# Batched matmul, hand-synchronised pipeline: the last store and the closing store waits move out of the critical section

A Trainium2 kernel in Tile, reviewed for correctness before it was run.

## The reference

~~~python
import numpy as np
def setup_inputs():
    batch, m, k, n = 16, 512, 512, 512
    return {
        "a": np.random.randn(batch, k, m).astype(np.float32),
        "b": np.random.randn(batch, k, n).astype(np.float32),
    }
def reference(a: np.ndarray, b: np.ndarray) -> np.ndarray:
    return np.matmul(a.transpose(0, 2, 1), b).astype(np.float32)
import numpy as _np_drawn
_drawn = setup_inputs
def setup_inputs():
    _np_drawn.random.seed(125490926)
    return _drawn()
~~~

## The kernel before

This version passed the check below.

~~~python
from contextlib import ExitStack
import concourse.bass as bass
import concourse.tile as tile
from concourse import bass_utils, mybir
from concourse._compat import with_exitstack
@with_exitstack
def kernel_body(
    ctx: ExitStack,
    tc: tile.TileContext,
    a: bass.AP,
    b: bass.AP,
    out: bass.AP,
):
    nc = tc.nc
    P = 128
    batch, K, M = a.shape
    _, _, N = b.shape
    KO = K // P
    MO = M // P
    f32 = mybir.dt.float32
    bf = mybir.dt.bfloat16
    a_v = a.rearrange("bat (ki ko) m -> bat ki ko m", ko=KO)
    b_v = b.rearrange("bat (ki ko) n -> bat ki ko n", ko=KO)
    out_v = out.rearrange("bat (mi mo) n -> bat mi mo n", mo=MO)
    LAG = 6
    NL = 5
    NB = 2
    NO = LAG + 2
    H = MO // 2
    pool = ctx.enter_context(tc.tile_pool(name="sb", bufs=1))
    psum = ctx.enter_context(tc.tile_pool(name="ps", bufs=1, space=bass.MemoryType.PSUM))
    a_ts = [pool.tile([P, KO, M], f32, name=f"a{j}") for j in range(NL)]
    b_ts = [pool.tile([P, KO, N], f32, name=f"b{j}") for j in range(NL)]
    abf_ts = [pool.tile([P, KO, M], bf, name=f"abf{j}") for j in range(NB)]
    bbf_ts = [pool.tile([P, KO, N], bf, name=f"bbf{j}") for j in range(NB)]
    o_ts = [pool.tile([P, MO, N], f32, name=f"o{j}") for j in range(NO)]
    ps_ts = [psum.tile([P, 2, N], f32, name=f"ps{j}") for j in range(NB * H)]
    s_a = [tc.alloc_semaphore(f"s_a{j}") for j in range(NL)]
    s_b = [tc.alloc_semaphore(f"s_b{j}") for j in range(NL)]
    s_o = [tc.alloc_semaphore(f"s_o{j}") for j in range(NO)]
    s_acast = tc.alloc_semaphore("s_acast")
    s_bcast = tc.alloc_semaphore("s_bcast")
    s_mm = tc.alloc_semaphore("s_mm")
    s_ev0 = tc.alloc_semaphore("s_ev0")
    s_ev1 = tc.alloc_semaphore("s_ev1")
    with tc.tile_critical(no_gpsimd_drain=True):
        def load(i):
            j = i % NL
            if i >= NL:
                nc.sync.wait_ge(s_acast, i - NL + 2)
            nc.sync.dma_start(a_ts[j][:], a_v[i]).then_inc(s_a[j], 16)
            nc.sync.dma_start(b_ts[j][:], b_v[i]).then_inc(s_b[j], 16)
        def store(i):
            nc.sync.wait_ge(s_ev1, i + 1)
            nc.sync.dma_start(out_v[i], o_ts[i % NO][:]).then_inc(s_o[i % NO], 16)
        for i in range(LAG):
            load(i)
        for i in range(batch):
            if i + LAG < batch:
                load(i + LAG)
            store(i)
        for j in range(NO):
            nc.sync.wait_ge(s_o[j], 16 * len(range(j, batch, NO)))
        for i in range(batch):
            n = 16 * (i // NL + 1)
            if i >= NB:
                nc.vector.wait_ge(s_mm, H * (i - NB + 1))
            nc.vector.wait_ge(s_a[i % NL], n)
            nc.vector.tensor_copy(out=abf_ts[i % NB][:], in_=a_ts[i % NL][:]).then_inc(s_acast, 1)
            nc.vector.wait_ge(s_b[i % NL], n)
            nc.vector.tensor_copy(out=bbf_ts[i % NB][:], in_=b_ts[i % NL][:]).then_inc(s_bcast, 1)
        nc.tensor.sem_inc(s_ev0, 1)
        with nc.tensor.Fori(0, batch // NB):
            for u in range(NB):
                a_m = abf_ts[u][:].rearrange("p ko (mi mo) -> p ko mo mi", mo=MO)
                nc.tensor.wait_ge(s_bcast, 1).then_inc(s_bcast, -1)
                nc.tensor.wait_ge(s_ev0, 1).then_inc(s_ev0, -1)
                for mo in range(MO):
                    for ko in range(KO):
                        mm = nc.tensor.matmul(
                            ps_ts[u * H + mo // 2][:, mo % 2, :],
                            a_m[:, ko, mo, :],
                            bbf_ts[u][:, ko, :],
                            start=(ko == 0),
                            stop=(ko == KO - 1),
                        )
                    if mo % 2:
                        mm.then_inc(s_mm, 1)
        for i in range(batch):
            if i >= NO:
                nc.scalar.wait_ge(s_o[i % NO], 16 * (i // NO))
            for h in range(H):
                nc.scalar.wait_ge(s_mm, H * i + h + 1)
                nc.scalar.copy(
                    out=o_ts[i % NO][:, 2 * h:2 * h + 2, :], in_=ps_ts[(i % NB) * H + h][:]
                ).then_inc(s_ev1 if h else s_ev0, 1)
_INS = ['a', 'b']
_OUTS = [((16, 512, 512), 'float32')]
def kernel(**inputs):
    import numpy as _np
    import concourse.bacc as _bacc
    import concourse.tile as _tile
    from concourse import mybir as _mybir
    from concourse.bass_utils import run_bass_kernel_spmd as _run
    nc = _bacc.Bacc("TRN2", target_bir_lowering=False, num_devices=1)
    arrays, args = {}, []
    for name in _INS:
        a = _np.ascontiguousarray(inputs[name])
        if a.dtype.kind in "iu":
            a = a.astype(_np.int64)
        arrays[f"in_{name}_dram"] = a
        args.append(nc.dram_tensor(f"in_{name}_dram", a.shape, _mybir.dt.from_np(a.dtype), kind="ExternalInput").ap())
    for i, (shape, dtype) in enumerate(_OUTS):
        dt = _mybir.dt.from_np(_np.dtype(dtype))
        args.append(nc.dram_tensor(f"out_{i}_dram", shape, dt, kind="ExternalOutput").ap())
    with _tile.TileContext(nc) as tc:
        kernel_body(tc, *args)
    r = _run(nc, [arrays], core_ids=[0])
    got = tuple(r.results[0][f"out_{i}_dram"] for i in range(len(_OUTS)))
    return got[0]
~~~

## The change

The kernel streams 16 batches through load, bf16 cast, matmul, PSUM evacuation and store, using hand-placed semaphores inside one critical section. This version issues the last batch's store after the critical section, so that Tile orders it behind the evacuation and its completion falls into the kernel's tail drain. The waits for the 15 earlier stores follow that last DMA, so their write receipts can overlap with it.

~~~diff
--- before.py
+++ after.py
@@ -57,11 +57,10 @@
             load(i)
         for i in range(batch):
             if i + LAG < batch:
                 load(i + LAG)
-            store(i)
-        for j in range(NO):
-            nc.sync.wait_ge(s_o[j], 16 * len(range(j, batch, NO)))
+            if i < batch - 1:
+                store(i)
         for i in range(batch):
             n = 16 * (i // NL + 1)
             if i >= NB:
                 nc.vector.wait_ge(s_mm, H * (i - NB + 1))
@@ -93,8 +92,11 @@
                 nc.scalar.wait_ge(s_mm, H * i + h + 1)
                 nc.scalar.copy(
                     out=o_ts[i % NO][:, 2 * h:2 * h + 2, :], in_=ps_ts[(i % NB) * H + h][:]
                 ).then_inc(s_ev1 if h else s_ev0, 1)
+    nc.sync.dma_start(out_v[batch - 1], o_ts[(batch - 1) % NO][:])
+    for j in range(NO):
+        nc.sync.wait_ge(s_o[j], 16 * len(range(j, batch - 1, NO)))
 _INS = ['a', 'b']
 _OUTS = [((16, 512, 512), 'float32')]
 def kernel(**inputs):
     import numpy as _np
~~~

## The check

The check is the build for the chip, then a run in the instruction-level simulator with its race detector on. The run must end, and the outputs must be finite and agree with the reference within bounds. The ways it can end:

A. it passes
B. a data race: two accesses to the same memory (SBUF, PSUM or DRAM) that nothing orders, a PSUM bank conflict among them
C. a semaphore race: a wait that different increments can meet, or an increment or clear that is not ordered with a wait and can change what the wait sees
D. deadlock or hang: instructions wait on each other for ever, whether the build finds the cycle, the simulator stops, or the run times out
E. NaN or inf turns up in an output or on the way
F. wrong values: finite, but they differ from the reference by more than the check allows
G. a read of memory that was never written or still holds another tile's data, or an access out of bounds
H. the build refuses the kernel: no space, an operand or instruction that the hardware rules do not allow, or a check of the builder such as low-precision accumulation
I. the chip stops the program with an error

## The review, before the run

**Last store against the last evacuation (least trusted).** Batch 15 uses `o_ts[7]`, written by two ScalarE copies in the critical section. The old `store(15)` was held by `nc.sync.wait_ge(s_ev1, 16)`. The sync queue now stops at `s_ev1 >= 15`, so no hand-placed semaphore orders `nc.sync.dma_start(out_v[batch - 1], o_ts[(batch - 1) % NO][:])` after those copies.

The order must come from Tile. The DMA is an ordinary Tile instruction reading a pool tile whose last writer is in the critical section. Tile should record a read-after-write dependency and wait for ScalarE's part of the section. The risk is an exit signal that does not cover completion of the last ScalarE copy, which would be a data race. Nothing in the code suggests that; the `no_gpsimd_drain` argument skips a drain only for GpSimd, which does no work here.

**Closing waits outside the section.** `nc.sync.wait_ge(s_o[j], ...)` names no tile, so it has no data dependency on the section.
- Placed before the section on the sync queue, it would block the loads for ever.
- The section comes first in program order, has no predecessors, and all its slots are free (`bufs=1`, distinct names). Priority order should issue it first.
- Moving the waits ahead of the last DMA is harmless. They need only stores 0 to 14, all issued inside the section.

A builder check against manual waits outside a critical section is possible, but no page states one.

**Counts on `s_o`.** Stores 0 to 14 remain on these semaphores. `range(j, 15, 8)` has two members for j = 0..6, giving 32, and one for j = 7, giving 16. Those are the exact totals. A leftover 32 for j = 7 would have hung; the bound was changed to `batch - 1`.

**Reuse of output tiles.** ScalarE waits for `s_o[i % NO] >= 16 * (i // NO)`, which is 16 for i = 8..15. Batch 15 therefore rewrites `o7` only after store 7 has landed. Store j+8 follows ScalarE's wait on store j through `s_ev1`, so two stores on one semaphore are never in flight together.

**Sync queue inside the section.** `load(i + LAG)` runs for i = 0..9 and is unchanged. At i = 15 neither a load nor a store is issued. Loads precede stores as before, and no wait left in the section depended on the removed one.

**Completion at the end.** The moved DMA has no `then_inc`, so Tile gives it a semaphore and its tail drain covers it. The seven `o` tiles with stores possibly in flight at section exit are not written again. The sync waits hold the tail until those stores have landed, before semaphores could be released.

**DRAM.** `out_v[15]` is a contiguous region disjoint from the other batches, so stores still in flight do not overlap it.

**Cast, matmul and PSUM.** These are unchanged. `s_mm` gains two per batch. The PE consumes one `s_bcast` and one `s_ev0` per batch, with one `s_ev0` credit seeded. The h = 1 bank pair of batch i is reused in batch i+2, after `s_ev0` from batch i+1, which ScalarE issues after its h = 1 copy of batch i. Accumulation is fp32 with `start=(ko == 0)`.

**Shapes, space and numerics.** Tiles, views and dtypes are unchanged. Per partition the tiles take 80 KiB of fp32 loads, 16 KiB of bf16 and 64 KiB of outputs, which is 160 KiB. PSUM uses four tiles of two banks, all eight. The moved store uses the same `(mi mo)` layout.

Chances: A 0.64, B 0.14, C 0.03, D 0.09, E 0.01, F 0.01, G 0.01, H 0.06, I 0.01

Forecast: A

## The result

The version deadlocked.

~~~text
DeadlockException: Deadlock detected!
  line 118, in kernel: with _tile.TileContext(nc) as tc:
~~~

## The repair

A later version passed the same check. Against the failing version:

~~~diff
--- before.py
+++ after.py
@@ -94,8 +94,9 @@
                     out=o_ts[i % NO][:, 2 * h:2 * h + 2, :], in_=ps_ts[(i % NB) * H + h][:]
                 ).then_inc(s_ev1 if h else s_ev0, 1)
     nc.sync.dma_start(out_v[batch - 1], o_ts[(batch - 1) % NO][:])
-    for j in range(NO):
-        nc.sync.wait_ge(s_o[j], 16 * len(range(j, batch - 1, NO)))
+    with tc.tile_critical(no_gpsimd_drain=True):
+        for j in range(NO):
+            nc.sync.wait_ge(s_o[j], 16 * len(range(j, batch - 1, NO)))
 _INS = ['a', 'b']
 _OUTS = [((16, 512, 512), 'float32')]
 def kernel(**inputs):
~~~

## Why

**The fault.** The change moves the store waits out of the critical section and leaves them as bare instructions:

`nc.sync.wait_ge(s_o[j], 16 * len(range(j, batch - 1, NO)))`

Outside `with tc.tile_critical(no_gpsimd_drain=True):`, Tile takes each instruction's data dependencies from the tensors it touches. These waits name no tile. Apart from the sync queue, the only link each has to the rest of the kernel is a hand-allocated semaphore, and every increment of it is issued inside the section by `nc.sync.dma_start(out_v[i], o_ts[i % NO][:]).then_inc(s_o[i % NO], 16)`.

**Code order.** The holder comes first: stores 0 to 14, issued from the sync queue inside the section. The last store follows, outside it. The waiter comes last: the eight `wait_ge` calls, also on the sync queue.

In that order the counts can be met. `range(j, 15, 8)` has two members for j = 0 to 6, so `s_o[0]` to `s_o[6]` need 32 and receive 32. It has one member for j = 7, so `s_o[7]` needs 16 and receives 16. The deadlock is therefore not a wrong total.

**A possible cycle.** No tile dependency holds the waits behind the section. If `s_o[0] >= 32` goes ahead of the section, the sync queue stops there and `load(0)` is never issued.
- `s_a[0]` stays at 0 and VectorE waits for 16.
- `s_bcast` stays at 0 and TensorE waits for 1.
- `s_mm` stays at 0 and ScalarE waits for 1.
- `s_ev1` stays at 0, and stores 0 and 8, the only sources of `s_o[0]`, sit behind the blocked wait.

The wait holds the sync queue, and the stores that would release it need that queue.

**The message.** `DeadlockException` is raised at `with _tile.TileContext(nc) as tc:`. Scheduling happens when that context exits, so this points to the build. The call to `_run` comes after it.

**The repair.** It wraps the unchanged loop in a second `with tc.tile_critical(no_gpsimd_drain=True):`. Semaphores, thresholds and engine are the same, and that version passed. The waits now sit in the construct meant for hand synchronisation, which Tile schedules as a unit. The pass shows that they are met there in the simulator run as well as accepted by the build.

The last store, `nc.sync.dma_start(out_v[batch - 1], o_ts[(batch - 1) % NO][:])`, stays outside any section in the passing version. It is not the fault, and neither are `if i < batch - 1:` or the bound `batch - 1`.

**Not settled.** The message names no instruction. It does not show whether the waits were really hoisted, or whether the builder's deadlock search failed to credit increments made inside the section to waits outside it. In the first case the repair removes a real cycle. In the second it puts a sound order into a form the builder accepts. What orders the second section after the first is not shown either. Restoring the waits for stores 0 to 14 to the end of the first section would also put them behind their stores; not run.

## On a chip

By the code, if the build had emitted the waits ahead of the section, the chip would hang too: the sync queue would block on `s_o[0]` before the first load. In the written order the counts are met and these waits would not cause a hang. The message does not say which order was chosen, and nothing shown ran this version on a chip.

## The review in hindsight

The review described this possible cycle and then gave it little weight. It wrote that the waits, "Placed before the section on the sync queue," would block the loads for ever, and closed the point with "Priority order should issue it first." That assumed code order stands in for a missing dependency.

No tile dependency in the code enforced that order. The waits name neither a tile nor the last DMA, and the section is the only producer of `s_o`. The suspicion was still open and deserved far more than 0.09.

The point "A builder check against manual waits outside a critical section is possible" was likewise left as a remark. The old code kept every hand-made wait inside the section, and the diff shows these as the only ones to leave it.

The review placed least trust in the last store. The repair leaves that line as it was, and the version passed. The counts of 32 and 16 were correct; they show only that the waits can be met in code order.

## What to carry to other kernels

When a hand-written semaphore wait moves out of a critical section in a Tile kernel, ask which tile dependency keeps it behind its producers. A bare `wait_ge` names no tile, and matching counts and code order do not establish that the build will accept it outside the section. Keep such waits in a critical section, as the passing version does, and check what orders that section after the producers; a DMA that reads a tile written in the section could stay outside here.
